# Output stores of the first sequence tile moved from the ScalarE DMA queue to the GpSimd queue, with their own completion semaphores

A Trainium2 kernel in raw Bass, reviewed for correctness before it was run.

## The reference

~~~python
import jax, jax.numpy as jnp
from jax import lax
import numpy as np
D_MODEL = 1024
BATCH = 1
SEQ = 2048
DEPTH = 1
CHUNK = 64
ROPE_THETA = 10000.0
EPS = 1e-6
NEG_INF = -1e30
ATT_HEAD_DIM = 64
ATT_WIDTH = D_MODEL // 2
ATT_HEADS = ATT_WIDTH // ATT_HEAD_DIM
ATT_KV_HEADS = ATT_HEADS // 4
ATT_GROUP = ATT_HEADS // ATT_KV_HEADS
KV_WIDTH = ATT_KV_HEADS * ATT_HEAD_DIM
WINDOW = 128
WINDOW_CHUNKS = WINDOW // CHUNK
WIN_KEYS = WINDOW_CHUNKS * CHUNK
HGRN_WIDTH = D_MODEL - ATT_WIDTH
HGRN_EXPAND = 128
HGRN_HEADS = HGRN_WIDTH // HGRN_EXPAND
HGRN_HEAD_K = HGRN_EXPAND
HGRN_HEAD_V = HGRN_WIDTH // HGRN_HEADS
D_MIX = ATT_WIDTH + HGRN_WIDTH
_IN_SIZES = (ATT_WIDTH, KV_WIDTH, KV_WIDTH, ATT_WIDTH,
             HGRN_WIDTH, HGRN_WIDTH, HGRN_WIDTH, HGRN_WIDTH)
P_IN = int(sum(_IN_SIZES))
SPLIT_POINTS = tuple(int(v) for v in np.cumsum(_IN_SIZES)[:-1])
kernel_name = "hybrid_swa_sink_hgrn2_block"
def rmsnorm(x, w):
    xf = x.astype(jnp.float32)
    y = xf * lax.rsqrt(jnp.mean(xf * xf, axis=-1, keepdims=True) + EPS) * w.astype(jnp.float32)
    return y.astype(x.dtype)
def rope(x, pos):
    half = x.shape[-1] // 2
    inv = ROPE_THETA ** (-jnp.arange(half, dtype=jnp.float32) / half)
    ang = pos.astype(jnp.float32)[:, None] * inv[None, :]
    cos = jnp.cos(ang)[None, :, None, :]
    sin = jnp.sin(ang)[None, :, None, :]
    xf = x.astype(jnp.float32)
    x1, x2 = xf[..., :half], xf[..., half:]
    out = jnp.concatenate([x1 * cos - x2 * sin, x2 * cos + x1 * sin], axis=-1)
    return out.astype(x.dtype)
def _shift_chunks(t, j, nc):
    if j == 0:
        return t
    pad = ((0, 0), (j, 0)) + ((0, 0),) * (t.ndim - 2)
    return jnp.pad(t, pad)[:, :nc]
def sliding_window_sink_attention(q, k, v, sinks):
    B, S = q.shape[0], q.shape[1]
    nc = S // CHUNK
    qc = q.reshape(B, nc, CHUNK, ATT_KV_HEADS, ATT_GROUP, ATT_HEAD_DIM)
    kc = k.reshape(B, nc, CHUNK, ATT_KV_HEADS, ATT_HEAD_DIM)
    vc = v.reshape(B, nc, CHUNK, ATT_KV_HEADS, ATT_HEAD_DIM)
    order = range(WINDOW_CHUNKS - 1, -1, -1)
    kb = jnp.concatenate([_shift_chunks(kc, j, nc) for j in order], axis=2)
    vb = jnp.concatenate([_shift_chunks(vc, j, nc) for j in order], axis=2)
    src_chunk = (jnp.arange(nc)[:, None] - (WINDOW_CHUNKS - 1)
                 + jnp.arange(WIN_KEYS)[None, :] // CHUNK)
    valid = src_chunk >= 0
    scale = ATT_HEAD_DIM ** -0.5
    s = jnp.einsum('bclhgd,bcmhd->bchglm', qc, kb).astype(jnp.float32) * scale
    s = jnp.where(valid[None, :, None, None, None, :], s, NEG_INF)
    sink = sinks.astype(jnp.float32).reshape(1, 1, ATT_KV_HEADS, ATT_GROUP, 1, 1)
    sink = jnp.broadcast_to(sink, s.shape[:-1] + (1,))
    p = jax.nn.softmax(jnp.concatenate([s, sink], axis=-1), axis=-1)[..., :-1]
    o = jnp.einsum('bchglm,bcmhd->bclhgd', p.astype(v.dtype), vb)
    return o.reshape(B, S, ATT_WIDTH)
def hgrn2_chunkwise(q, f_logit, i, lb):
    B, S = q.shape[0], q.shape[1]
    nc = S // CHUNK
    f32 = jnp.float32
    f = lb[None, None] + (1.0 - lb[None, None]) * jax.nn.sigmoid(f_logit.astype(f32))
    log_f = jnp.log(f)
    kk = 1.0 - f
    qf = q.astype(f32).reshape(B, nc, CHUNK, HGRN_HEADS, HGRN_HEAD_K)
    kf = kk.reshape(B, nc, CHUNK, HGRN_HEADS, HGRN_HEAD_K)
    vf = i.astype(f32).reshape(B, nc, CHUNK, HGRN_HEADS, HGRN_HEAD_V)
    G = jnp.cumsum(log_f.reshape(B, nc, CHUNK, HGRN_HEADS, HGRN_HEAD_K), axis=2)
    q_dec = qf * jnp.exp(G)
    k_dec = kf * jnp.exp(-G)
    causal = jnp.tril(jnp.ones((CHUNK, CHUNK), dtype=bool))
    A = jnp.einsum('bclhk,bcmhk->bchlm', q_dec, k_dec)
    A = jnp.where(causal[None, None, None], A, 0.0)
    o_intra = jnp.einsum('bchlm,bcmhv->bclhv', A, vf)
    G_last = G[:, :, -1]
    k_to_end = kf * jnp.exp(G_last[:, :, None] - G)
    U = jnp.einsum('bclhk,bclhv->bchkv', k_to_end, vf)
    decay = jnp.exp(G_last)
    def step(state, inp):
        d, u = inp
        return d[..., None] * state + u, state
    S0 = jnp.zeros((B, HGRN_HEADS, HGRN_HEAD_K, HGRN_HEAD_V), f32)
    _, S_prev = lax.scan(step, S0, (jnp.moveaxis(decay, 1, 0), jnp.moveaxis(U, 1, 0)))
    S_prev = jnp.moveaxis(S_prev, 0, 1)
    o_inter = jnp.einsum('bclhk,bchkv->bclhv', q_dec, S_prev)
    o = (o_intra + o_inter).reshape(B, S, HGRN_HEADS, HGRN_HEAD_V)
    return o.astype(q.dtype)
def setup_inputs(seed: int = 0) -> dict:
    key = jax.random.key(seed)
    ks = jax.random.split(key, 8)
    x = jax.random.normal(ks[0], (BATCH, SEQ, D_MODEL), jnp.float32)
    w_norm_pre = 1.0 + 0.01 * jax.random.normal(ks[1], (DEPTH, D_MODEL), jnp.float32)
    w_in = jax.random.normal(ks[2], (DEPTH, D_MODEL, P_IN), jnp.float32) * D_MODEL ** -0.5
    attn_sinks = 0.5 * jax.random.normal(ks[3], (DEPTH, ATT_HEADS), jnp.float32)
    hgrn_lb = 0.1 * jax.random.normal(ks[4], (DEPTH + 1, HGRN_WIDTH), jnp.float32)
    hgrn_norm = 1.0 + 0.01 * jax.random.normal(ks[5], (DEPTH, HGRN_HEAD_V), jnp.float32)
    w_out = jax.random.normal(ks[6], (DEPTH, D_MIX, D_MODEL), jnp.float32) * D_MIX ** -0.5
    w_norm_post = 1.0 + 0.01 * jax.random.normal(ks[7], (DEPTH, D_MODEL), jnp.float32)
    return {"x": x, "w_norm_pre": w_norm_pre, "w_in": w_in, "attn_sinks": attn_sinks,
            "hgrn_lb": hgrn_lb, "hgrn_norm": hgrn_norm, "w_out": w_out,
            "w_norm_post": w_norm_post}
def reference(x, w_norm_pre, w_in, attn_sinks, hgrn_lb, hgrn_norm, w_out, w_norm_post):
    B, S = x.shape[0], x.shape[1]
    pos = jnp.arange(S, dtype=jnp.int32)
    lb_all = jnp.cumsum(jax.nn.softmax(hgrn_lb.astype(jnp.float32), axis=0), axis=0)
    for l in range(DEPTH):
        h = rmsnorm(x, w_norm_pre[l])
        proj = h @ w_in[l]
        q_a, k_a, v_a, z_a, q_r, f_r, i_r, z_r = jnp.split(proj, SPLIT_POINTS, axis=-1)
        q_a = rope(q_a.reshape(B, S, ATT_HEADS, ATT_HEAD_DIM), pos)
        k_a = rope(k_a.reshape(B, S, ATT_KV_HEADS, ATT_HEAD_DIM), pos)
        v_a = v_a.reshape(B, S, ATT_KV_HEADS, ATT_HEAD_DIM)
        o_a = sliding_window_sink_attention(q_a, k_a, v_a, attn_sinks[l]) * jax.nn.silu(z_a)
        lb = lb_all[l].reshape(HGRN_HEADS, HGRN_HEAD_K)
        o_r = hgrn2_chunkwise(q_r.reshape(B, S, HGRN_HEADS, HGRN_HEAD_K),
                              f_r.reshape(B, S, HGRN_HEADS, HGRN_HEAD_K),
                              i_r.reshape(B, S, HGRN_HEADS, HGRN_HEAD_V), lb)
        o_r = rmsnorm(o_r, hgrn_norm[l]).reshape(B, S, HGRN_WIDTH) * jax.nn.silu(z_r)
        y = jnp.concatenate([o_a, o_r], axis=-1) @ w_out[l]
        x = x + rmsnorm(y, w_norm_post[l])
    return x
_drawn_inputs = setup_inputs
def setup_inputs(seed=0):
    import zlib
    import numpy as np
    out = dict(_drawn_inputs(seed))
    spreads = {}
    factors = {'w_norm_pre': 3.397, 'attn_sinks': 64.0, 'hgrn_norm': 37.797, 'w_norm_post': 46.243}
    for name, (base, spread) in spreads.items():
        noise = np.random.default_rng([zlib.crc32(name.encode()), seed]).standard_normal(out[name].shape)
        drawn = base * np.exp(spread * noise) if base else spread * noise
        out[name] = __import__('jax').numpy.asarray(drawn.astype(out[name].dtype))
    for name, factor in factors.items():
        out[name] = (out[name] * factor).astype(out[name].dtype)
    return out
~~~

## The kernel before

This version passed the check below.

Parts that the change does not touch are left out, as marked.

~~~python
import math
from contextlib import ExitStack
import numpy as np
import concourse.bass as bass
from concourse import mybir
FP32 = mybir.dt.float32
FP32R = mybir.dt.float32r
INT32 = mybir.dt.int32
ALU = mybir.AluOpType
ACT = mybir.ActivationFunctionType
AX = mybir.AxisListType
P = 128
SEQ, D_MODEL = 2048, 1024
N = 512
TILES = SEQ // N
KT = D_MODEL // P
CHUNK = 64
CHUNKS = N // CHUNK
PAIRS = N // P
HEADS = 4
QT = 4
EPS = 1e-6
NEG_INF = -1e30
SCALE = 0.125
ROPE_THETA = 10000.0
K_TILE, V_TILE = 0, 1
# ... lines 27 to 29 left out
LATE = 6
WT = OUT0 + KT
ROPE_TILES = [K_TILE] + [Q0 + j for j in range(QT)]
RAW_SLOTS = 4
SPLIT_SLOT = [s for r in (4, 4, 4, 4, 4, 4, 4, 3, 3) for s in range(r)]
FAST = 1
T_TILES = 8
# ... lines 37 to 39 left out
FAST_ROWS = [B11, B11 + 1, T3, T3 + 1, B21, T2, T4, B21 + 1, T2 + 1, T4 + 1, T1, T1 + 1, B22, B22 + 1]
FAST_WT = OUT0 + len(FAST_ROWS)
SPLIT_SLOT += [w % 4 for w in range(FAST_WT)] * (TILES - FAST)
assert WT == 34 and OUT0 == 26 and FAST_WT % 4 == 0 and FAST == 1
UNITS = [(w, k, i) for w, ks in ((P1A, (0, 1)), (P1B, (2, 3)), (P7A, (0, 1)), (P7B, (2, 3)), (P2A, (0, 1)), (P6A, (0, 1)), (P4A, (0, 1)))
# ... lines 45 to 60 left out
XSQ = [s for s in range(PAIR0 + 3, OUT0) if (s - 1 - H0) % 4 != 0][:KT]
MIXA = {SCORES0 + CHUNKS + 4: (0, 1), SCORES0 + CHUNKS + 5: (2, 3)}
H_PARTS = {OUT0 + 1: (0, 1, 2), OUT0 + 2: (3, 4, 5), OUT0 + 3: (6, 7)}
XSUM = 2
V_TURN = SCORES0
V_PLACE = tuple(range(V_TILE + 1, V_TILE + 5))
STORES = ((2, (0, 1), 2), (3, (0,), 3), (3, (1,), 4), (0, (0, 1), 6), (1, (0, 1), 8))
LAST_STORES = STORES[:-1] + ((1, (0,), 7), (1, (1,), 8))
PLAIN_STORES = ((0, (0, 1), 1, 1), (1, (0, 1), 3, 0), (2, (0, 1), 4, 2), (3, (0,), 5, 0), (3, (1,), 6, 0))
SUMS_IN = {(FAST - 1, OUT0): (0, 1), (FAST, 5): (2,), (FAST, 6): (3,), (FAST, 7): (4,), (FAST, 8): (5,), (FAST, 9): (6,), (FAST, 10): (7,)}
SUMS_SPLIT = {3 + k: (k,) for k in range(T_TILES)}
RES_AT = ((WT - 3, WT - 1),) * FAST + ((None, None),) * (TILES - FAST - 1) + ((H0, H0 + 1),)
# ... lines 73 to 88 left out
FRESH = WT + LATE
DVE_LOW = range(4, FRESH)
FIRST_SPLIT = 2
ENTRY = [(w, k - lag, part) for first, last in ((0, 2), (2, 4), (4, 6), (6, 8)) for w in (K_TILE, V_TILE)
         for k in range(first, last + 1) for lag, part in ((0, 0), (1, 1), (1, 2)) if first <= k - lag < last]
Y_POOL = (0, 2)
P_STEP = SCORES0 + 2 * PAIRS - 1
DVE_TURN = 1
FILL = {1: 1, 2: 1}
class Count:
    def __init__(self, sem, per_tile, early=None):
        early = per_tile if early is None else early
        self.sem, self.sizes, self.per_tile = sem, [early] * FAST + [per_tile] * (TILES - FAST), max(early, per_tile)
    def start(self, engine):
        engine.sem_inc(self.sem, self.per_tile)
    def after(self, tile, i):
        assert -self.per_tile <= i < self.sizes[tile]
        return self.per_tile + (sum(self.sizes[:tile]) if tile >= 0 else tile * self.per_tile) + i + 1
def hybrid_block(nc, x, x_rows, weights, cos, sin, vectors, w_post, squares, out, kept, t_rows):
    ctx = ExitStack()
    with ctx:
        def sb(name, shape, dt=FP32):
            return ctx.enter_context(nc.sbuf_tensor(name, [P] + shape, dt))
        def sem(name):
            return ctx.enter_context(nc.semaphore(name))
# ... lines 114 to 120 left out
        mix_hi, mix_lo = sb("mix_hi", [KT, N], FP32R), sb("mix_lo", [KT, N], FP32R)
        w_hi, w_lo = (sb(n, [max(SPLIT_SLOT) + 1, KT, P], FP32R) for n in ("w_hi", "w_lo"))
        q_gate = sb("q_gate", [2 * QT, N])
        queries = q_gate[:, 0:QT, :].rearrange("p q n -> p (q n)").rearrange(
            "p (h c j n) -> p h c j n", h=2, c=CHUNKS, j=2)
        p_flip = q_gate[:, 0:2, :].rearrange("p q (b n) -> p (q b) n", n=P)
        k_t = sb("k_t", [2, PAIRS + 1, CHUNK])
        k_slots = k_t[:, :, :, :].rearrange("p s i n -> p (s i) n")
# ... lines 129 to 168 left out
        pair_state = probs[:, 0:PAIRS, :]
        a11, a21 = q_gate[:, QT:, 0:2 * P], q_gate[:, QT:, 2 * P:]
        s3 = q_gate[:, 0:2, :].rearrange("p q (k n) -> p (q k) n", k=2)
        s_tmp = q_gate[:, 2:4, :].rearrange("p q (k n) -> p (q k) n", k=2)[:, 0:3, :]
        p1 = [probs_t[:, 4 * i:4 * i + 4, :].rearrange("p b n -> p (b n)") for i in range(2)]
        u2 = [f_a[:, :], f_b[:, :]]
# ... lines 175 to 180 left out
        bank = [ctx.enter_context(nc.psum_tensor(f"bank{i}", [P, N], FP32)) for i in range(4)]
        head_b = bank[3]
        score_b, turn_b = (ctx.enter_context(nc.psum_tensor(n, [P, 2, N], FP32)) for n in ("score_b", "turn_b"))
        sum_b, att_o, value_b, out_b = turn_b[:, 0, :], turn_b[:, 0, :], turn_b[:, 1, :], turn_b[:, 1, :]
        def acc(w):
            return bank[w % 4 if w <= query(0) else w % 3]
        y_bank = (score_b[:, 0, :], bank[2], bank[0], bank[1]), (turn_b[:, 0, :], score_b[:, 1, :], turn_b[:, 1, :], head_b)
        x_bank, w_bank = (score_b[:, 0, :], turn_b[:, 0, :]), (bank[2], bank[1])
        y_pair, v_bank = (bank[0], head_b), (turn_b[:, 1, :], score_b[:, 1, :])
        x_quarter = [sem(f"x_quarter{k}") for k in range(0, KT, 2)]
        tables_loaded, x_head = sem("tables_loaded"), sem("x_head")
        w_loaded = [sem(f"w_loaded{i}") for i in range(RAW_SLOTS)]
        w_half = [sem(f"w_half{i}") for i in range(2)]
        hi_half, lo_half = ([sem(f"{n}_half{i}") for i in range(2)] for n in ("hi", "lo"))
        w_saved = [sem(f"w_saved{i}") for i in range(max(SPLIT_SLOT) + 1)]
        w_ready = [sem(f"w_ready{i}") for i in range(max(SPLIT_SLOT) + 1)]
        res_loaded = sem("res_loaded")
        stored = [sem(f"stored{i}") for i in range(2)]
        def count(name, per_tile):
            return Count(sem(name), per_tile)
        tile_done = Count(sem("tile_done"), FAST_WT, WT - 2)
        half_done = Count(sem("half_done"), 3, 0)
        x_summed, y_done, values_turned = count("x_summed", 1), count("y_done", 8), count("values_turned", 1)
        scored, turned, weighed = (count(n, PAIRS) for n in ("scored", "turned", "weighed"))
        kv_turned, a_done, u_done = (count(n, HEADS) for n in ("kv_turned", "a_done", "u_done"))
        o_done, o_summed = count("o_done", HEADS), count("o_summed", HEADS)
        hi_split, swapped = count("hi_split", WT), count("swapped", len(ROPE_TILES))
        gate_ln, gate_sig = (count(n, QT + HEADS) for n in ("gate_ln", "gate_sig"))
        f_ln, f_sig, f_log, f_exp = (count(n, HEADS) for n in ("f_ln", "f_sig", "f_log", "f_exp"))
        p_exp, p_turned, v_win_ready = count("p_exp", PAIRS), count("p_turned", PAIRS), count("v_win_ready", 1)
        kv_ready, o_squared, o_rstd = (count(n, HEADS) for n in ("kv_ready", "o_squared", "o_rstd"))
        mixa_hi, mixh_hi = count("mixa_hi", QT), count("mixh_hi", HEADS)
        x_squared, h_hi_done = count("x_squared", KT), count("h_hi_done", KT)
# ... lines 214 to 223 left out
        f_arg, f_d_scaled = count("f_arg", HEADS), count("f_d_scaled", HEADS)
        y_read, y_biased, finished = count("y_read", 8), count("y_biased", 1), Count(sem("finished"), 8, 8 - len(Y_POOL))
        dve_step = count("dve_step", 1 + len(ROPE_TILES) + PAIRS * 5 + HEADS * 8)
        dve_setup, lb_step, s_step = sem("dve_setup"), sem("lb_step"), sem("s_step")
# ... lines 228 to 237 left out
        x_added = count("x_added", KT - 1)
        y_scaled, finished_pool = count("y_scaled", 2), Count(sem("finished_pool"), 0, 2)
        k_blocks, v_blocks = sem("k_blocks"), sem("v_blocks")
        x_high, x_low = sem("x_high"), sem("x_low")
        values_flipped, v_rows = sem("values_flipped"), sem("v_rows")
        pool_setup = sem("pool_setup")
        def gate_log(t, i):
            return score_b[:, 0, :] if t >= FAST and i == QT + 2 else g_a[:, :]
        def forget_log(t, h):
            return turn_b[:, 0, :] if t >= FAST and h >= 2 else f_a[:, :]
        def forget_gate(t, h):
            return turn_b[:, 0, :] if t >= FAST and h >= 2 else f_b[:, :]
        def loaded(sems, uses, tile, i, n=1):
            return (sems, tile * (16 * n * uses) + 16 * n * (i + 1))
        def wait_raw(engine, i):
            engine.wait_ge(w_loaded[i % RAW_SLOTS], 16 * (i // RAW_SLOTS + 1))
        def uses(slot, start, end):
            return SPLIT_SLOT[start:end].count(slot)
        def wait_saved(engine, i):
            slot = SPLIT_SLOT[i]
            engine.wait_ge(w_saved[slot], 32 * uses(slot, LATE, min(i, FRESH)))
        def wait_slot(engine, i):
            if before(i) is None:
                return
            tile, v = where(before(i))
            if tile >= FAST:
                engine.wait_ge(tile_done.sem, tile_done.after(tile, v))
            elif v in (OUT0 + 3, WT - 1):
                engine.wait_ge(y_done.sem, y_done.after(tile, 3 if v == OUT0 + 3 else 7))
            else:
                engine.wait_ge(tile_done.sem, tile_done.after(tile, v - (v > OUT0 + 3)))
        def wait_split(engine, tile, w):
            slot, i = SPLIT_SLOT[index(tile, w)], index(tile, w)
            if i < FRESH:
                engine.wait_ge(lo_split.sem, lo_split.after(tile, w))
            else:
                engine.wait_ge(w_ready[slot], 32 * uses(slot, FRESH, i + 1))
        def v_tok(t, h):
            return v_spare if t >= DVE_TURN and h % 2 else kv_tok[:, 1, :]
# ... lines 277 to 280 left out
        def state_pairs(t):
            return PAIRS if t + 1 < TILES else PAIRS - 1
        def chunk(c, n=1):
            return slice(c * CHUNK, (c + n) * CHUNK)
# ... lines 285 to 290 left out
        def _(sp):
            def load_x(tile, k):
                if k == 0:
                    sp.wait_ge(h_lo_done.sem, h_lo_done.after(tile - 1, -1))
                    sp.wait_ge(x_squared.sem, x_squared.after(tile - 1, -1))
                    sp.wait_ge(finished.sem, finished.after(tile - 2, -1))
                    sp.wait_ge(finished_pool.sem, finished_pool.after(tile - 2, -1))
                sp.dma_start(x_in[:, k:k + 2, :],
                             x[bass.ts(tile, P), k * N:(k + 2) * N].rearrange("p (k n) -> p k n", n=N)).then_inc(x_quarter[k // 2], 16)
            def load_raw(i):
                if i >= RAW_SLOTS:
# ... lines 302 to 330 left out
            def store_y(t, stores):
                for b, cols, pieces in stores:
                    sp.wait_ge(finished.sem, finished.after(t, pieces - 1))
                    sp.dma_start(out[bass.ds(t * N + b * P, P), cols[0] * N:(cols[-1] + 1) * N].rearrange("p (h n) -> p h n", n=N),
                                 q_gate[:, 2 * b + cols[0]:2 * b + cols[-1] + 1, :]).then_inc(stored[b // 2], 16)
            def load_tables(t):
                sp.wait_ge(roped.sem, roped.after(t - 1, -1))
                sp.dma_start(cos_t[:, :], cos[bass.ts(t, P), :]).then_inc(tables_loaded, 16)
                sp.dma_start(sin_t[:, :], sin[bass.ts(t, P), :]).then_inc(tables_loaded, 16)
            def load_residual(t, half):
                k = half * KT // 2
                if t + 1 < TILES:
                    sp.wait_ge(h_lo_done.sem, h_lo_done.after(t + 1, k + KT // 2 - 1))
                else:
                    sp.wait_ge(h_lo_done.sem, h_lo_done.after(t, -1))
                    sp.wait_ge(x_squared.sem, x_squared.after(t, -1))
                    sp.wait_ge(finished.sem, finished.after(t - 1, -1))
                    sp.wait_ge(finished_pool.sem, finished_pool.after(t - 1, -1))
                sp.dma_start(x_in[:, k:k + KT // 2, :].rearrange("p (b h) n -> p b (h n)", h=2),
                             x_rows[bass.ds(t * N + half * 2 * P, 2 * P), :].rearrange("(b p) f -> p b f", p=P)).then_inc(res_loaded, 16)
            def load_half(w, half):
                k = slice(half * KT // 2, (half + 1) * KT // 2)
# ... lines 353 to 365 left out
            load_first_x(6)
            for t in range(TILES):
                for w in range(tiles_of(t)):
                    i = index(t, w)
# ... lines 370 to 380 left out
                    if t == 0 and w == RAW_SLOTS:
                        load_tables(0)
                    if w - H0 in range(0, KT, 2) and t + 1 < TILES:
                        load_x(t + 1, w - H0)
                    if w == OUT0 and t + 1 < TILES:
                        load_tables(t + 1)
                    if w == 1 and t > FAST:
                        load_residual(t - 1, 0)
                        load_residual(t - 1, 1)
                    if w == RAW_SLOTS - 1 and t > FAST:
                        store_y(t - 1, STORES)
                    if w == RES_AT[t][0]:
                        load_residual(t, 0)
                    if w == RES_AT[t][1]:
                        load_residual(t, 1)
            store_y(TILES - 1, LAST_STORES)
            sp.wait_ge(stored[0], 32 * TILES + 48)
            sp.wait_ge(stored[1], 48 * TILES + 32)
        @block.tensor
        def _(pe):
            for c in (tile_done, half_done, x_summed, y_done, values_turned, scored, turned, weighed, kv_turned, a_done, u_done, o_done, o_summed):
                c.start(pe)
            def sum_x(tile):
                if tile <= FAST:
                    pe.wait_ge(y_read.sem, y_read.after(tile, -4))
                else:
                    pe.wait_ge(y_posted.sem, y_posted.after(tile, -1))
                if tile:
                    pe.wait_ge(x_low, tile)
                    pe.matmul(sum_b, ones_r[:, :], mix_hi[:, 0, :], start=True, stop=False, skip_group_check=True)
                    pe.matmul(sum_b, ones_r[:, :], mix_lo[:, 0, :], start=False, stop=True,
                              skip_group_check=True).then_inc(x_summed.sem, 1)
                    return
# ... lines 414 to 488 left out
            def head_scores(t, h):
                pe.wait_ge(k_mid_done.sem, k_mid_done.after(t, h))
                pe.wait_ge(tile_read.sem, tile_read.after(t, value(h)))
                if t < DVE_TURN:
                    turn_head(t, h)
                if t + 1 < TILES or h == 0:
                    pe.wait_ge(carried.sem, carried.after(t, h - 1))
                else:
# ... lines 497 to 531 left out
            def between(t, w, m):
# ... lines 533 to 535 left out
                if w == V_TURN and m == 4 and t < DVE_TURN:
                    pe.wait_ge(stored[1], 32)
                    turn_values(t)
                if m == 4 and not odd:
# ... lines 540 to 690 left out
        def _(act):
# ... lines 692 to 783 left out
            for k in range(KT):
                act.activation(q_gate[:, k, :], x_in[:, k, :], ACT.Square).then_inc(x_squared.sem, 1)
            for i in range(2):
                act.dma_start(sq_in[:, i, :], squares[:, i * P:(i + 1) * P]).then_inc(stored[1], 16)
            for h in range(2):
                act.dma_start(w_post_t[:, h, :], w_post[:, h * N:(h + 1) * N]).then_inc(stored[0], 16)
            act.wait_ge(dve_setup, 2)
            act.activation(lb_e[:, :], lb_e[:, :], ACT.Exp).then_inc(act_setup, 1)
            for t in range(TILES):
                links[0] = 0
                for s in range(WT):
# ... lines 795 to 797 left out
                    if s == XSUM:
                        act.wait_ge(x_summed.sem, x_summed.after(t, 0))
                        rstd(t, sum_b, x_scale[:, :], D_MODEL).then_inc(x_rstd.sem, 1)
                    for k in H_PARTS.get(s, ()) if t + 1 < TILES else ():
                        round_h(t + 1, k)
                    if s == K_TILE + 1:
# ... lines 804 to 914 left out
                    for j in MIXA.get(s, ()) if t < FAST else ():
                        act.wait_ge(gated.sem, gated.after(t, PAIRS - 1))
                        act.activation(mix_hi[:, j, :], q_gate[:, QT + j, :], ACT.Copy).then_inc(mixa_hi.sem, 1)
                    if s in XSQ and t + 1 < TILES:
                        square_x(t + 1, XSQ.index(s))
                    if s == OUT0 + 4 and t < FAST:
# ... lines 921 to 944 left out
                    for i in range(2):
                        act.wait_ge(y_took.sem, y_took.after(t, 6 + i))
                        square_fast(t, 4 + i, u4[i], 6 + i)
                        scale_of(t, i, 2 + i)
                    act.wait_ge(half_done.sem, half_done.after(t, 2))
                    square_fast(t, 6, x_bank[0], 4)
                    scale_of(t, 2, 0)
                    act.wait_ge(tile_done.sem, tile_done.after(t, P3B))
                    square_fast(t, 7, x_bank[1], 5)
                    scale_of(t, 3, 1)
                if t + 1 < TILES:
                    act.wait_ge(x_added.sem, x_added.after(t + 1, KT - 2))
                    act.activation(mix_hi[:, 0, :], x_acc[:, :], ACT.Copy).then_inc(x_high, 1)
                    for i in splits(t + 1, 0):
                        split_hi(i)
                    for b, cols, pieces, pool_pieces in PLAIN_STORES if t < FAST else ():
                        act.wait_ge(finished.sem, finished.after(t, pieces - 1))
                        if pool_pieces:
                            act.wait_ge(finished_pool.sem, finished_pool.after(t, pool_pieces - 1))
                        act.dma_start(out[bass.ds(t * N + b * P, P), cols[0] * N:(cols[-1] + 1) * N].rearrange("p (h n) -> p h n", n=N),
                                      q_gate[:, 2 * b + cols[0]:2 * b + cols[-1] + 1, :]).then_inc(stored[b // 2], 16)
            assert links[0] == act_step.per_tile, links[0]
        @block.vector
        def _(dve):
            for c in (tile_read, roped, gate_arg, f_gate, f_scan, a_masked, state_done, carried, o_gated,
                      head_mixed, m_sub, gated, p_normed, k_mid_done, gate_done, f_arg, f_d_scaled, h_lo_done, y_read, y_biased, finished, dve_step,
                      s_made, a_sum, y_took, y_posted):
                c.start(dve)
            links = [0]
            def then(tile, instruction):
                instruction.then_inc(dve_step.sem, 1)
                dve.wait_ge(dve_step.sem, dve_step.after(tile, links[0]))
                links[0] += 1
            def low_h(tile, k):
                dve.wait_ge(h_hi_done.sem, h_hi_done.after(tile, k))
                dve.scalar_tensor_tensor(h_lo[:, k, :], x_in[:, k, :], w_pre[:, k:k + 1], h_hi[:, k, :],
# ... lines 981 to 1007 left out
            for i in (2, 3):
                dve.wait_ge(hi_split.sem, hi_split.after(0, i))
                dve.tensor_tensor(w_lo[:, i, :, :], w_raw[:, i, :, :], w_hi[:, i, :, :], ALU.subtract).then_inc(lo_split.sem, 1)
            dve.tensor_tensor(lb_m[:, :], lb_in[:, 0:HEADS], lb_in[:, HEADS:], ALU.max).then_inc(lb_step, 1)
            dve.wait_ge(lb_step, 1)
            dve.tensor_tensor(lb_e[:, 0:HEADS], lb_in[:, 0:HEADS], lb_m[:, :], ALU.subtract)
            dve.tensor_tensor(lb_e[:, HEADS:], lb_in[:, HEADS:], lb_m[:, :], ALU.subtract).then_inc(dve_setup, 1)
            for k in range(2, KT, 2):
                dve.wait_ge(x_squared.sem, x_squared.after(0, k + 1))
                if k > 2:
                    dve.wait_ge(sum_step, k // 2 - 1)
                dve.tensor_tensor(q_gate[:, 0:2, :], q_gate[:, 0:2, :], q_gate[:, k:k + 2, :], ALU.add).then_inc(sum_step, 1)
            dve.wait_ge(sum_step, KT // 2 - 1)
            dve.tensor_tensor(x_acc[:, :], q_gate[:, 0, :], q_gate[:, 1, :], ALU.add).then_inc(x_added.sem, x_added.per_tile)
            dve.wait_ge(act_setup, 1)
            dve.tensor_tensor(lb_m[:, :], lb_e[:, 0:HEADS], lb_e[:, HEADS:], ALU.add).then_inc(lb_step, 1)
# ... lines 1024 to 1033 left out
            def rope_turn(t, r):
                a, b = ((f_a, f_b), (f_c, f_d))[r % 2]
                if r == 0:
                    dve.wait_ge(tables_loaded, t * 32 + 32)
                    dve.wait_ge(x_rstd.sem, x_rstd.after(t, 0))
                    dve.tensor_tensor(cos_t[:, :], cos_t[:, :], x_scale[:, :], ALU.mult)
                    then(t, dve.tensor_tensor(sin_t[:, :], sin_t[:, :], x_scale[:, :], ALU.mult))
                dve.wait_ge(swapped.sem, swapped.after(t, r))
                dve.wait_ge(k_mid_done.sem, k_mid_done.after(t, -1))
                dve.tensor_tensor(a[:, :], acc(ROPE_TILES[r])[:, :], cos_t[:, :], ALU.mult).then_inc(tile_read.sem, 1)
                then(t, dve.tensor_tensor(b[:, :], b[:, :], sin_t[:, :], ALU.mult))
                if r == 0:
                    split = lambda ap: ap.rearrange("p (i s n) -> p s i n", s=2, n=CHUNK)
                    last = dve.tensor_tensor(k_t[:, :, 0:PAIRS, :], split(a[:, :]), split(b[:, :]), ALU.add)
                else:
                    dve.wait_ge(stored[0], t * 32 + 32)
                    last = dve.tensor_tensor(queries[:, (r - 1) // 2, :, (r - 1) % 2, :], per_chunk(a[:, :]),
                                             per_chunk(b[:, :]), ALU.add)
                last.then_inc(roped.sem, 1)
            def gate_scale(t, w, i):
                dve.wait_ge(tile_done.sem, tile_done.after(t, w))
                dve.wait_ge(gate_done.sem, gate_done.after(t, i - 1))
                dve.tensor_tensor(g_b[:, :], acc(w)[:, :], x_scale[:, :], ALU.mult).then_inc(tile_read.sem, 1)
            def gate_first(t, i):
                dve.wait_ge(gate_ln.sem, gate_ln.after(t, i))
                dve.scalar_tensor_tensor(g_a[:, :], g_b[:, :], 0.0, gate_log(t, i), ALU.min, ALU.subtract).then_inc(gate_arg.sem, 1)
            def gate_second(t, i, dst):
                dve.wait_ge(gate_sig.sem, gate_sig.after(t, i))
                if i < QT:
                    dve.tensor_tensor(dst, g_b[:, :], g_a[:, :], ALU.mult).then_inc(gate_done.sem, 1)
                else:
# ... lines 1065 to 1071 left out
            def carry_head(t, h):
# ... lines 1073 to 1076 left out
                for p in range(1, PAIRS):
# ... lines 1078 to 1084 left out
                    if p < state_pairs(t):
                        then(t, follows)
                if t + 1 < TILES:
                    dve.tensor_scalar(carry[:, h, :], pair_state[:, PAIRS - 1, :], to_end[:, h % 2, PAIRS - 1:], None, ALU.mult).then_inc(carried.sem, 1)
            def turn_keys(t, h):
# ... lines 1090 to 1106 left out
            def softmax_first(t, q):
# ... lines 1108 to 1116 left out
                else:
                    then(t, dve.reduce_max(top[:, :], src, axis=AX.X))
                then(t, dve.tensor_tensor(s_max[:, :], top[:, :], sink8[:, :], ALU.max))
                dve.tensor_tensor(sink_d[:, :], sink8[:, :], s_max[:, :], ALU.subtract)
                dve.wait_ge(turned.sem, turned.after(t, q - 1))
# ... lines 1122 to 1140 left out
            def copy_y(t, half, b):
                dve.wait_ge(y_squared.sem, y_squared.after(t, 4 * half + b))
                dve.tensor_tensor(q_gate[:, 2 * b + half, :], y_bank[half][b][:, :], w_post_t[:, half, :], ALU.mult).then_inc(y_read.sem, 1)
            def sum_head(t, h):
                dve.wait_ge(head_mixed.sem, head_mixed.after(t, h))
# ... lines 1146 to 1155 left out
            def post(t, i, src, b, half):
                dst = q_gate[:, 2 * b + half, :]
                if half:
                    dve.scalar_tensor_tensor(dst, src, -1.0, w_post_t[:, half, :], ALU.mult, ALU.mult).then_inc(y_posted.sem, 1)
                else:
                    dve.tensor_tensor(dst, src, w_post_t[:, half, :], ALU.mult).then_inc(y_posted.sem, 1)
            def finish_y(t, b, half):
                y = q_gate[:, 2 * b + half, :]
                dve.scalar_tensor_tensor(y, y, y_scale[:, b:b + 1], x_in[:, 2 * b + half, :], ALU.mult, ALU.add).then_inc(finished.sem, 1)
            def post_last(t, i):
                dve.wait_ge(y_squared.sem, y_squared.after(t, 6 + i))
                post(t, 6 + i, x_bank[i], i, 1)
            def out_fast(t):
# ... lines 1169 to 1192 left out
                for i in range(2):
                    dve.wait_ge(y_took.sem, y_took.after(t, 6 + i))
                    post(t, 4 + i, u4[i], 2 + i, 1)
                if t + 1 < TILES:
                    for i in range(2):
                        post_last(t, i)
# ... lines 1199 to 1201 left out
                for i, b in enumerate((2, 3, 0, 1)):
                    if t + 1 == TILES and b < 2:
                        post_last(t, b)
                    dve.wait_ge(y_rstd.sem, y_rstd.after(t, i))
# ... lines 1206 to 1208 left out
            for t in range(TILES):
                links[0] = 0
                for s in range(WT):
# ... lines 1212 to 1246 left out
                    if kind == 2:
# ... lines 1248 to 1260 left out
                        for i in splits(t, s - 1) if t == 0 else ():
                            split_lo(i)
                    for k in H_PARTS.get(s, ()) if t + 1 < TILES else ():
                        low_h(t + 1, k)
                    if not odd and 0 <= q < PAIRS:
# ... lines 1266 to 1275 left out
                    if odd and 1 <= q < PAIRS or s == SCORES0 + 2 * PAIRS + 2:
                        gates = q_gate[:, QT:, pair(q - 1)].rearrange("p j (c n) -> p j c n", c=2)
                        dve.wait_ge(weighed.sem, weighed.after(t, q - 1))
                        if q == 1:
# ... lines 1280 to 1282 left out
                    for h in range(HEADS):
                        if s == out_step(h) - 1 and h < HEADS - 1:
                            carry_head(t, h)
                    if kind == 1:
                        dve.wait_ge(f_exp.sem, f_exp.after(t, h_of))
                        dve.wait_ge(a_done.sem, a_done.after(t, h_of - 1))
                        dve.tensor_tensor(k_mid[:, :], f_a[:, :], f_b[:, :], ALU.mult).then_inc(k_mid_done.sem, 1)
                        dve.tensor_tensor(f_d[:, :], f_d[:, :], x_scale[:, :], ALU.mult).then_inc(f_d_scaled.sem, 1)
                        for i in splits(t, s - 1) if t == 0 else ():
                            split_lo(i)
                    if kind == 3:
                        if h_of == HEADS - 1 and t:
                            carry_head(t, h_of)
                        gate_first(t, QT + h_of)
                    if 0 <= s - 1 - Z0 < QT:
                        dve.wait_ge(stored[1], t * 48 + 32)
                        gate_second(t, s - 1 - Z0, q_gate[:, s - 1 - Z0 + QT, :])
                    if kind == 0:
                        dve.wait_ge(f_sig.sem, f_sig.after(t, h_of))
                        then(t, dve.tensor_scalar(forget_gate(t, h_of), f_a[:, :], lb_rest[:, h_of:h_of + 1], lb[:, h_of:h_of + 1],
                                                  ALU.mult, ALU.add))
                        dve.tensor_scalar(f_a[:, :], forget_gate(t, h_of), -1.0, 1.0, ALU.mult, ALU.add).then_inc(f_gate.sem, 1)
                    if kind == 3:
                        gate_second(t, QT + h_of, z_r[:, :])
                        if h_of == HEADS - 1 and t == 0:
                            carry_head(t, h_of)
                    if s == SCORES0 + 2 * PAIRS + 2:
                        dve.tensor_copy(k_t[:, 0, PAIRS, :], k_t[:, 1, PAIRS - 1, :])
                        dve.tensor_copy(v_win[64:128, 0, :], v_win[64:128, CHUNKS - 1, :])
                    if kind == 0:
                        dve.wait_ge(f_log.sem, f_log.after(t, h_of))
# ... lines 1314 to 1338 left out
                for b in range(4):
                    if b == 3 and t + 1 < TILES:
                        dve.wait_ge(x_high, t + 1)
                        dve.tensor_tensor(mix_lo[:, 0, :], x_acc[:, :], mix_hi[:, 0, :], ALU.subtract).then_inc(x_low, 1)
# ... lines 1343 to 1354 left out
        def _(pool):
            for c in (lo_split, o_low, mixa_lo, mixh_lo, x_added,
                      y_scaled, finished_pool, s_low):
                c.start(pool)
            def split_lo(i):
# ... lines 1360 to 1397 left out
            sum_add(3, block_rows(B21))
            for t in range(TILES):
                for s in range(WT):
                    q, odd = divmod(s - SCORES0, 2)
                    h_of, kind = divmod(s - 1 - H0, 4) if H0 < s <= OUT0 else (0, None)
                    for h in range(HEADS):
                        if s == out_step(h) + 1:
                            pool.wait_ge(o_squared.sem, o_squared.after(t, h))
                            pool.tensor_tensor(o_sq_lo, o_sq[:, :], o_sq_hi, ALU.subtract).then_inc(o_low.sem, 1)
                    if s - 1 in XSQ[1:] and t + 1 < TILES:
                        add_x(t + 1, XSQ.index(s - 1))
                    if t >= FAST and s - 1 in MIXA:
                        first = MIXA[s - 1][0] == 0
                        cols = slice(0, 2 * P) if first else slice(2 * P, N)
                        pool.wait_ge(mixa_hi.sem, mixa_hi.after(t, 1 if first else QT - 1))
                        pool.tensor_tensor(mix_lo[:, 0:QT, cols], a11 if first else s3, mix_hi[:, 0:QT, cols], ALU.subtract).then_inc(mixa_lo.sem, 2)
                    for j in MIXA.get(s - 1, ()) if t < FAST else ():
                        pool.wait_ge(mixa_hi.sem, mixa_hi.after(t, j))
                        pool.tensor_tensor(mix_lo[:, j, :], q_gate[:, QT + j, :], mix_hi[:, j, :], ALU.subtract).then_inc(mixa_lo.sem, 1)
                    for h in range(HEADS):
                        if s == out_step(h) + 3 and h < HEADS - 1:
# ... lines 1419 to 1424 left out
                    for i in splits(t, s):
                        if i not in DVE_LOW:
                            split_lo(i)
                    for k in SUMS_SPLIT.get(s, ()) if t == FAST else ():
                        save_sum(k)
                if t >= FAST:
                    continue
                pool.wait_ge(y_read.sem, y_read.after(t, 3))
                pool.wait_ge(res_loaded, t * 32 + 32)
                for b in Y_POOL:
                    y = q_gate[:, 2 * b, :]
                    pool.wait_ge(y_rstd.sem, y_rstd.after(t, b))
                    pool.tensor_tensor(y, y, y_scale[:, b:b + 1].broadcast_to([P, N]), ALU.mult).then_inc(y_scaled.sem, 1)
                    pool.wait_ge(y_scaled.sem, y_scaled.after(t, b // 2))
                    pool.tensor_tensor(y, y, x_in[:, 2 * b, :], ALU.add).then_inc(finished_pool.sem, 1)
def weight_tiles(w_in, w_out):
    head = lambda start, j: slice(start + 64 * j, start + 64 * j + 64)
    starts = np.cumsum([0, 512, 128, 128, 512, 512, 512, 512])
    q_a, k_a, v_a, z_a, q_r, f_r, i_r, z_r = (int(v) for v in starts)
    columns = [w_in[:, k_a:k_a + P], w_in[:, v_a:v_a + P]]
    for start in (q_a, z_a):
        columns += [w_in[:, head(start, j + QT * g)] for j in range(QT) for g in range(2)]
    for h in range(HEADS):
        columns += [w_in[:, start + P * h:start + P * (h + 1)] for start in (f_r, q_r, i_r, z_r)]
    columns = np.concatenate(columns, axis=1).reshape(KT, P, OUT0, P).transpose(2, 1, 0, 3)
    rows = [w_out[head(0, j + QT * g)] for j in range(QT) for g in range(2)] + [w_out[512:]]
    rows = np.concatenate(rows, axis=0).reshape(4, 2, P, 2, N).transpose(3, 0, 2, 1, 4)
    return np.concatenate([columns.reshape(OUT0 * P, KT * P), rows.reshape(KT * P, KT * P)], axis=0)
def rope_tables():
    half = 32
    inv = np.float32(ROPE_THETA) ** (-np.arange(half, dtype=np.float32) / np.float32(half))
    angle = inv[:, None] * np.arange(SEQ, dtype=np.float32)[None, :]
    cos, sin = np.cos(angle), np.sin(angle)
    cos, sin = np.concatenate([cos] * 4, axis=0), np.concatenate([-sin, sin, -sin, sin], axis=0)
    tiled = lambda a: np.ascontiguousarray(a.reshape(P, TILES, N).transpose(1, 0, 2).reshape(TILES * P, N), dtype=np.float32)
    return tiled(cos), tiled(sin)
def kernel(x, w_norm_pre, w_in, attn_sinks, hgrn_lb, hgrn_norm, w_out, w_norm_post):
    import concourse.bacc as bacc
    from concourse.bass_utils import run_bass_kernel_spmd
    x = np.asarray(x)
    by_tile = x[0].reshape(TILES, N, KT, P).transpose(0, 3, 2, 1).reshape(TILES * P, KT * N)
    cos, sin = rope_tables()
    by_partition = lambda v: np.asarray(v).reshape(-1, P).T
# ... lines 1468 to 1480 left out
    aps = [nc.dram_tensor(name, a.shape, FP32, kind="ExternalInput").ap() for name, a in arrays.items()]
    out = nc.dram_tensor("out", (SEQ, D_MODEL), FP32, kind="ExternalOutput").ap()
    kept = [nc.dram_tensor(f"kept_{part}", ((WT + T_TILES) * P, KT * P), FP32, kind="Internal").ap() for part in ("hi", "lo")]
    t_rows = nc.dram_tensor("t_rows", (T_TILES * P, KT * P), FP32, kind="Internal").ap()
# ... lines 1485 to 1488 left out
~~~

## The change

The five output stores of tile 0 are issued from GpSimd, right after the additions that engine already does for that tile. ScalarE can then go from tile 0 to tile 1 without waiting for the finished rows. The stores get their own semaphore pair `pool_stored`, and `stored` keeps the start-up loads and the SP stores. A helper `wait_stored` and the final SP waits are recounted to match.

~~~diff
--- before.py
+++ after.py
@@ -194,9 +194,9 @@
         hi_half, lo_half = ([sem(f"{n}_half{i}") for i in range(2)] for n in ("hi", "lo"))
         w_saved = [sem(f"w_saved{i}") for i in range(max(SPLIT_SLOT) + 1)]
         w_ready = [sem(f"w_ready{i}") for i in range(max(SPLIT_SLOT) + 1)]
         res_loaded = sem("res_loaded")
-        stored = [sem(f"stored{i}") for i in range(2)]
+        stored, pool_stored = ([sem(f"{n}{i}") for i in range(2)] for n in ("stored", "pool_stored"))
         def count(name, per_tile):
             return Count(sem(name), per_tile)
         tile_done = Count(sem("tile_done"), FAST_WT, WT - 2)
         half_done = Count(sem("half_done"), 3, 0)
@@ -250,8 +250,12 @@
         def loaded(sems, uses, tile, i, n=1):
             return (sems, tile * (16 * n * uses) + 16 * n * (i + 1))
         def wait_raw(engine, i):
             engine.wait_ge(w_loaded[i % RAW_SLOTS], 16 * (i // RAW_SLOTS + 1))
+        def wait_stored(engine, i, t):
+            engine.wait_ge(stored[i], 32 + (32, 48)[i] * max(t - FAST, 0))
+            if t:
+                engine.wait_ge(pool_stored[i], (32, 48)[i])
         def uses(slot, start, end):
             return SPLIT_SLOT[start:end].count(slot)
         def wait_saved(engine, i):
             slot = SPLIT_SLOT[i]
@@ -393,10 +397,12 @@
                         load_residual(t, 0)
                     if w == RES_AT[t][1]:
                         load_residual(t, 1)
             store_y(TILES - 1, LAST_STORES)
-            sp.wait_ge(stored[0], 32 * TILES + 48)
-            sp.wait_ge(stored[1], 48 * TILES + 32)
+            sp.wait_ge(stored[0], 32 * (TILES - FAST) + 48)
+            sp.wait_ge(stored[1], 48 * (TILES - FAST) + 32)
+            for i in range(2):
+                sp.wait_ge(pool_stored[i], (32, 48)[i])
         @block.tensor
         def _(pe):
             for c in (tile_done, half_done, x_summed, y_done, values_turned, scored, turned, weighed, kv_turned, a_done, u_done, o_done, o_summed):
                 c.start(pe)
@@ -956,14 +962,8 @@
                     act.wait_ge(x_added.sem, x_added.after(t + 1, KT - 2))
                     act.activation(mix_hi[:, 0, :], x_acc[:, :], ACT.Copy).then_inc(x_high, 1)
                     for i in splits(t + 1, 0):
                         split_hi(i)
-                    for b, cols, pieces, pool_pieces in PLAIN_STORES if t < FAST else ():
-                        act.wait_ge(finished.sem, finished.after(t, pieces - 1))
-                        if pool_pieces:
-                            act.wait_ge(finished_pool.sem, finished_pool.after(t, pool_pieces - 1))
-                        act.dma_start(out[bass.ds(t * N + b * P, P), cols[0] * N:(cols[-1] + 1) * N].rearrange("p (h n) -> p h n", n=N),
-                                      q_gate[:, 2 * b + cols[0]:2 * b + cols[-1] + 1, :]).then_inc(stored[b // 2], 16)
             assert links[0] == act_step.per_tile, links[0]
         @block.vector
         def _(dve):
             for c in (tile_read, roped, gate_arg, f_gate, f_scan, a_masked, state_done, carried, o_gated,
@@ -1045,9 +1045,9 @@
                 if r == 0:
                     split = lambda ap: ap.rearrange("p (i s n) -> p s i n", s=2, n=CHUNK)
                     last = dve.tensor_tensor(k_t[:, :, 0:PAIRS, :], split(a[:, :]), split(b[:, :]), ALU.add)
                 else:
-                    dve.wait_ge(stored[0], t * 32 + 32)
+                    wait_stored(dve, 0, t)
                     last = dve.tensor_tensor(queries[:, (r - 1) // 2, :, (r - 1) % 2, :], per_chunk(a[:, :]),
                                              per_chunk(b[:, :]), ALU.add)
                 last.then_inc(roped.sem, 1)
             def gate_scale(t, w, i):
@@ -1294,9 +1294,9 @@
                         if h_of == HEADS - 1 and t:
                             carry_head(t, h_of)
                         gate_first(t, QT + h_of)
                     if 0 <= s - 1 - Z0 < QT:
-                        dve.wait_ge(stored[1], t * 48 + 32)
+                        wait_stored(dve, 1, t)
                         gate_second(t, s - 1 - Z0, q_gate[:, s - 1 - Z0 + QT, :])
                     if kind == 0:
                         dve.wait_ge(f_sig.sem, f_sig.after(t, h_of))
                         then(t, dve.tensor_scalar(forget_gate(t, h_of), f_a[:, :], lb_rest[:, h_of:h_of + 1], lb[:, h_of:h_of + 1],
@@ -1436,8 +1436,14 @@
                     pool.wait_ge(y_rstd.sem, y_rstd.after(t, b))
                     pool.tensor_tensor(y, y, y_scale[:, b:b + 1].broadcast_to([P, N]), ALU.mult).then_inc(y_scaled.sem, 1)
                     pool.wait_ge(y_scaled.sem, y_scaled.after(t, b // 2))
                     pool.tensor_tensor(y, y, x_in[:, 2 * b, :], ALU.add).then_inc(finished_pool.sem, 1)
+                for b, cols, pieces, pool_pieces in PLAIN_STORES:
+                    pool.wait_ge(finished.sem, finished.after(t, pieces - 1))
+                    if pool_pieces:
+                        pool.wait_ge(finished_pool.sem, finished_pool.after(t, pool_pieces - 1))
+                    pool.dma_start(out[bass.ds(t * N + b * P, P), cols[0] * N:(cols[-1] + 1) * N].rearrange("p (h n) -> p h n", n=N),
+                                  q_gate[:, 2 * b + cols[0]:2 * b + cols[-1] + 1, :]).then_inc(pool_stored[b // 2], 16)
 def weight_tiles(w_in, w_out):
     head = lambda start, j: slice(start + 64 * j, start + 64 * j + 64)
     starts = np.cumsum([0, 512, 128, 128, 512, 512, 512, 512])
     q_a, k_a, v_a, z_a, q_r, f_r, i_r, z_r = (int(v) for v in starts)
~~~

## The check

The check is the build for the chip, then a run in the instruction-level simulator with its race detector on. The run must end, and the outputs must be finite and agree with the reference within bounds. The ways it can end:

A. it passes
B. a data race: two accesses to the same memory (SBUF, PSUM or DRAM) that nothing orders, a PSUM bank conflict among them
C. a semaphore race: a wait that different increments can meet, or an increment or clear that is not ordered with a wait and can change what the wait sees
D. deadlock or hang: instructions wait on each other for ever, whether the build finds the cycle, the simulator stops, or the run times out
E. NaN or inf turns up in an output or on the way
F. wrong values: finite, but they differ from the reference by more than the check allows
G. a read of memory that was never written or still holds another tile's data, or an access out of bounds
H. the build refuses the kernel: no space, an operand or instruction that the hardware rules do not allow, or a check of the builder such as low-precision accumulation
I. the chip stops the program with an error

## The review, before the run

**Counts on `stored`.** ScalarE adds 32 to each semaphore at start-up, through the `w_post` and `squares` loads. SP's `STORES` for tiles 1 and 2 add 32 to `stored[0]` and 48 to `stored[1]`; `LAST_STORES` adds 48 and 48.
- Totals are 32+32+32+48 = 144 and 32+48+48+48 = 176.
- The final waits are 32·3+48 = 144 and 48·3+32 = 176, so they match.
- `wait_stored` asks `stored[0]` for 32, 32, 64, 96 at t = 0 to 3, and `stored[1]` for 32, 32, 80, 128. Those are the start-up loads plus the SP stores of tiles 1 to t-1.
- The PE wait `pe.wait_ge(stored[1], 32)` runs only at t = 0 and still means the `squares` loads.

**Counts on `pool_stored`.** `PLAIN_STORES` has b = 0, 1 (32 on index 0) and b = 2, 3, 3 (48 on index 1). Each wait asks for the whole total, so no partial completion of several DMAs can satisfy it. This is the rule in the Trainium skill, "DMA: Bandwidth & Descriptors". No semaphore is shared between the GpSimd and hardware queues. An early SP increment cannot satisfy a `stored` wait, because tile 1's stores follow tile 1's `finished`.

**Sources of the stores.** `q_gate` rows are written by DVE `finish_y` and by the GpSimd addition. Each store keeps its `finished` wait, and b = 0 and b = 2 keep `finished_pool`. GpSimd waits on its own semaphore before the DMA reads its result. `finished` counts 6 at tile 0, and `pieces` goes up to 6.

**Reuse of `q_gate`.** Tile 1 first writes rows 0 to 3 in `rope_turn`, after `wait_stored(dve, 0, t)`, and rows 4 to 7 in `gate_second`, after `wait_stored(dve, 1, t)`. The split `b // 2` matches these halves. Views such as `p_flip`, `a11` and `s3` are used later, behind DVE work.

**Least trusted place: ordering that ScalarE used to carry.** ScalarE entered tile 1 only after `finished` 6 and `finished_pool` 2, so its tile-1 work ordered other engines after those reads. The exposed buffer is `x_in`. `load_x(2, 0)` waits for `finished.after(0, -1)` = 8, which is only the start value, so the real order is transitive.
- It now runs through DVE. `tile_read` for the second query tile follows the first query's `wait_stored(dve, 0, 1)`, and PE needs that read to reuse the bank.
- SP's slot waits on tile-1 `tile_done` come after that. By `w` = H0, which covers `x_in[:, 0:2]`, this includes `pool_stored[0]` and hence `finished_pool` 1.
- The read of `x_in[:, 4, :]` for b = 2 is covered by `pool_stored[1]` in the first `gate_second`. That precedes the next Z tile's `tile_read`, well before `load_x(2, 4)` four steps later.
- SP's exact prefetch distance is not shown. With four slots, a load waits for the tile four earlier, which is enough.
- `x_acc`: GpSimd waits for `finished` 6 before `add_x(2)`, so for those additions DVE's read for `mix_lo` is ordered directly.
- `y_scale` is rewritten at the end of tile 1, after all of this.

**Deadlock.** GpSimd now waits for DVE's six tile-0 pieces before entering tile 1. DVE's tail needs `x_high`, `y_rstd` and the residual loads. `x_high` needs `x_added`, which GpSimd gives inside tile 0's step loop, since `XSQ` ends before OUT0. `y_rstd` precedes the removed stores in ScalarE's program. Nothing in DVE's tail needs GpSimd's tile-1 work. DVE then waits for `pool_stored`, whose DMAs need nothing from tile 1.

**Build.** The stores are plain fp32 copies from SBUF to DRAM with matching [128, 1 or 2, 512] shapes. Two more semaphores still leave the visible total below the 256 on the core, of which some are reserved. GpSimd DMAs need the descriptor scratch in SBUF. The construction of `nc` is not shown, which leaves a small risk there.

**Numerics and bounds.** Values, row ranges and columns are unchanged. VectorE's two-port modes can delay GpSimd's descriptor generation (the Trainium skill, "SBUF — State Buffer"), which costs time only.

Chances: A 86%, B 6%, C 2%, D 3%, E 0.5%, F 1%, G 0.5%, H 0.7%, I 0.3%.

Forecast: A.

## The result

The version failed with a data race.

~~~text
RaceCondition: Single-core race (core 0)
WRITE(x_in) without proper synchronization with prior op READ(x_in) which is Pool instruction #38, but this WRITE is only synchronized with Pool instructions through #36. The current op is SDMA packets on HWDGE queue of SP (qSPDynamicHW) engines 0,1,2,3,4,5,6,7,8,9,10,11,12,13,14,15 (#144 on engine 0).
Prior Instruction I-9716 :  PL TensorTensor wait:S[y_scaled]>=3 out=[dt.float32@q_gate_set:[[4096, 128], [1, 512]]] in=[dt.float32@q_gate_set:[[4096, 128], [1, 512]], dt.float32@x_in_set:[[4096, 128], [1, 512]]] op=AluOpType.add  update:S[finished_pool]++1
Current Instruction I-300 :  SP DMACopy wait:S[finished_pool]>=2 out=[dt.float32@x_in_set:[[4096, 128], [1, 1024]]] in=[dt.float32@in_x_set+1048576:[[4096, 128], [1, 1024]]] queue=qSPDynamicHW mode=Copy oob_is_err=True cce_op=AluOpType.bypass single_packet=False ant_dge_precooked=True  update:S[x_quarter0]+=16
~~~

## The repair

A later version passed the same check. Against the failing version:

~~~diff
--- before.py
+++ after.py
@@ -292,19 +292,19 @@
             return slice(p * P, (p + 1) * P)
         block = ctx.enter_context(nc.Block())
         @block.sync
         def _(sp):
             def load_x(tile, k):
                 if k == 0:
                     sp.wait_ge(h_lo_done.sem, h_lo_done.after(tile - 1, -1))
                     sp.wait_ge(x_squared.sem, x_squared.after(tile - 1, -1))
                     sp.wait_ge(finished.sem, finished.after(tile - 2, -1))
-                    sp.wait_ge(finished_pool.sem, finished_pool.after(tile - 2, -1))
+                    sp.wait_ge(finished_pool.sem, finished_pool.after(tile - 2, -1) if tile != FAST + 1 else finished_pool.after(FAST - 1, 1))
                 sp.dma_start(x_in[:, k:k + 2, :],
                              x[bass.ts(tile, P), k * N:(k + 2) * N].rearrange("p (k n) -> p k n", n=N)).then_inc(x_quarter[k // 2], 16)
             def load_raw(i):
                 if i >= RAW_SLOTS:
                     sp.wait_ge(lo_split.sem, lo_split.after(0, 0) + i - RAW_SLOTS)
                 w, slot = i % WT, i % RAW_SLOTS
                 sp.dma_start(w_raw[:, slot, :, :],
                              weights[w * P:(w + 1) * P, :].rearrange("p (k m) -> p k m", k=KT)).then_inc(w_loaded[slot], 16)
             def save_split(i):
~~~

## Why

**The two accesses.** The earlier operation is GpSimd's residual addition, `pool.tensor_tensor(y, y, x_in[:, 2 * b, :], ALU.add)`. Its printed wait is `y_scaled` >= 3. `y_scaled` has `per_tile` 2, so `after(0, 0)` = 2+0+0+1 = 3. That makes it b = 0 of tile 0, reading `x_in[:, 0, :]`.

The later operation is SP's `load_x`. It increments `x_quarter0`, so k = 0. Its source offset 1048576, taken in elements, is 2 × 128 × 4096, so it loads tile 2 into `x_in[:, 0:2, :]`.

**The wait that does not wait.** `finished_pool` is `Count(sem("finished_pool"), 0, 2)`: sizes [2, 0, 0, 0], `per_tile` 2, and `start` adds 2. `load_x(2, 0)` waits for `finished_pool.after(0, -1)` = 2+0-1+1 = 2, the value printed in the message. The start increment alone meets it. The two additions of tile 0 raise the count to 3 and 4.

**What ordered them before.** In the passing version ScalarE waited for `finished_pool.after(0, 0)` and `after(0, 1)`, through `PLAIN_STORES`, before it entered tile 1. Its `x_rstd` for tile 1 then gates `rope_turn` at r = 0. That can reach SP through the key tile's `tile_read`, PE's reuse of the bank and `tile_done`. The change removes ScalarE's waits and leaves the too-small count in `load_x` as it was.

**Why the new chain can miss.** It enters through `wait_stored(dve, 0, t)` at r = 1. In `rope_turn`, the first query's `tile_read` increment stands above that wait, so among the queries the first increment to follow it is the second query's.

From `weight_tiles` and OUT0 = 26, the queries are w = 2 to 5 and H0 is 10. On tile 1, slot and bank are w % 4 here. If SP at w = 10 has loaded weights only up to w = 10, its last slot wait is for tile 6. PE's tile 6 reuses the bank of w = 2, whose read precedes the stored-wait. Tile 7, which reuses the bank of w = 3, would be the first one ordered after `pool_stored[0]`. The chain then falls one tile short.

SP's weight loads and PE's bank waits are left out, so this route is a derivation. The message shows the outcome: SP is synchronized with GpSimd only through #36, and the read is #38.

**The repair.** For tile == FAST + 1 = 2 the wait becomes `finished_pool.after(FAST - 1, 1)` = 2+0+1+1 = 4. That is the completion of both GpSimd additions, b = 0 and b = 2. SP runs in program order, so the later quarters of tile 2, including rows 4 and 5, are covered too.

The wait is a direct one on the last GpSimd reader, so it cures the fault and does not merely satisfy the checker. Tile 1 still waits for 0 and tile 3 for 4, as before. The repair leaves the stores on GpSimd and the `stored` and `pool_stored` counts alone, so those counts are not the cause.

**Not settled.** The evidence does not show which semaphore gave the synchronization through #36. It also does not show whether the checker would have reported the b = 2 read next.

## On a chip

It could do harm: if GpSimd were late, tile 2's input would overwrite tile 0's residual in `x_in[:, 0, :]` and those output rows would be wrong. This rests on the code and on the Trainium skill, "Trainium Architecture — The Big Picture", by which engines are ordered only through semaphores. In the simulation the read came first, and no chip timing is shown.

## The review in hindsight

The review chose the right buffer and the right kind of place, `x_in` and the ordering ScalarE used to carry. It also saw that the `finished` wait for tile 2 is only the start value. The `finished_pool` wait on the next line is too: 2, which `start` supplies.

It then closed the suspicion with "SP's exact prefetch distance is not shown. With four slots, a load waits for the tile four earlier, which is enough."

That was asserted without numbers. Four before w = H0 = 10 is tile 6. With w % 4 banks, tile 6 needs the `tile_read` of w = 2, the first query, and `rope_turn` issues that increment before `wait_stored(dve, 0, t)`. The review had itself named the second query's `tile_read` as the one that follows the first query's wait, which points to tile 7.

The omitted SP lines kept the full chain from being proved. The printed lines were enough to show that "four earlier" did not by itself close it, and B deserved far more than 6%.

## What to carry to other kernels

When waits are taken off one engine, list every later overwrite that was ordered only through that engine, and compute each explicit wait's threshold against the semaphore's start value. A threshold that the start increment meets orders none of the work that follows the start. Where a replacement chain runs through slot and bank reuse, write the tile numbers out link by link and note whether each increment stands before or after the new wait in its engine's code. If a link cannot be shown, put in a direct wait that counts the completion of the readers concerned, as this repair does for GpSimd's two additions, and check which increments can meet it and whether other engines still read the buffer.
